# A change to a kernel

A Trainium2 kernel in raw Bass. Each change is traced through the code before it is run; then its result is given, and at the end why.

## The inputs

From the reference program:

~~~python
D_MODEL = 1024
BATCH = 1
SEQ = 512
DEPTH = 2
CHUNK = 64
MEM_LEN = 256
SGU_BLOCK = 128
A_GROUPS = 4
A_WIDTH = D_MODEL // 2
A_GROUP_DIM = A_WIDTH // A_GROUPS
POOL_WINDOWS = (2, 4, 8, 16)
B_WIDTH = D_MODEL // 2
B_GROUP_DIM = B_WIDTH // len(POOL_WINDOWS)
C_WIDTH = D_MODEL
CONV_K = 3
XATTN_HEADS = 4
XATTN_HEAD_DIM = D_MODEL // XATTN_HEADS
D_FF = ((8 * D_MODEL // 3 + 127) // 128) * 128
FFN_CONV_K = 3
LN_EPS = 1e-5
DEEPNORM_ALPHA = (2 * DEPTH) ** 0.25
DEEPNORM_BETA = (8 * DEPTH) ** -0.25
N_EVEN = (DEPTH + 1) // 2
N_ODD = DEPTH // 2
DEPTH_2 = 1
HEAD_DIM = 64
D_RWKV = 512
D_ATT = 512
D_MIX = D_RWKV + D_ATT
N_RWKV_HEADS = D_RWKV // HEAD_DIM
N_ATT_HEADS = D_ATT // HEAD_DIM
LORA_W = 64
LORA_A = 64
N_LEFT_CHUNKS = 8
BAND = (N_LEFT_CHUNKS + 1) * CHUNK
REL_CLIP = 128
N_REL = CHUNK + REL_CLIP
RMS_EPS = 1e-6
GN_EPS = 64e-5
D_SHIFT = 4 * D_RWKV + LORA_W + LORA_A
D_IN = D_SHIFT + 4 * D_ATT
_drawn_inputs = setup_inputs
def setup_inputs(seed=0):
    out = dict(first_inputs(seed))
    for name, value in second_inputs(seed + 1).items():
        if name != "x":
            out[name + "_2"] = value
    return out
def setup_inputs(seed=0):
    import zlib
    import numpy as np
    out = dict(_drawn_inputs(seed))
    spreads = {}
    factors = {'sgu_ln_g': 7.416,
     'sgu_ln_b': 8.0,
     'sgu_b': 2.964,
     'ffn_conv_b': 8.0,
     'b_ada_2': 4.616,
     'w2_2': 5.457,
     'k_k_2': 39.01,
     'k_a_2': 6.187,
     'lnx_g_2': 4.535,
     'lnx_b_2': 26.996,
     'q_norm_g_2': 8.0,
     'k_norm_g_2': 8.0,
     'rel_bias_2': 6.832}
    for name, (base, spread) in spreads.items():
        noise = np.random.default_rng([zlib.crc32(name.encode()), seed]).standard_normal(out[name].shape)
        drawn = base * np.exp(spread * noise) if base else spread * noise
        out[name] = jnp.asarray(drawn.astype(out[name].dtype))
    for name, factor in factors.items():
        out[name] = (out[name] * factor).astype(out[name].dtype)
    return out
~~~

## The kernel

This version passes the check below. Parts that the changes do not touch are left out, as marked.

~~~python
from contextlib import ExitStack
import concourse.bass as bass
from concourse import mybir
F = mybir.dt.float32
FR = mybir.dt.float32r
ALU = mybir.AluOpType
ACT = mybir.ActivationFunctionType
AX = mybir.AxisListType
P = 128
D = 1024
T = 512
DFF = 2816
ALPHA = 4.0 ** 0.25
NR = 4
NH = 5
# ... lines 16 to 31 left out
    def up(self, *names):
        self.n += self.step
        for name in names:
            self.values[name] = self.n
        self.latest[self.engine] = (self.sem, self.n)
        return self.sem, self.step
    def at(self, name):
        return self.sem, 1 if self.counted is None else self.counted[name]
class Banks:
# ... lines 41 to 43 left out
    def take(self, name):
        i = self.idle.pop(0)
        self.former[name], self.holder[i], self.place[name] = self.holder.get(i), name, i
        return self.tiles[i]
    def back(self, *names):
        self.idle += [self.place[name] for name in names]
    def tile(self, name):
        return self.tiles[self.place[name]]
    def vacant(self, name):
        old = self.former[name]
        if old is None or self.counted is None:
            return []
        return [self.counted[old]]
    def empties(self, name, sig, *events):
        got = sig.up(*events)
        self.values[name] = (sig.sem, sig.n)
        return got
def build(nc, I, out):
    with ExitStack() as ctx:
        def sb(name, shape, dt=F):
            return ctx.enter_context(nc.sbuf_tensor(name, shape, dt))
        XR = sb("XR", [P, 4, D])
        RAW = [sb(f"RAW{i}", [P, 2, 512]) for i in range(NR)]
        GB = sb("GB", [P, 2048])
# ... lines 68 to 72 left out
        SCR = sb("SCR", [P, 3136])
        CST = sb("CST", [P, 144])
        VEC = sb("VEC", [P, 384])
        SM = sb("SM", [P, 256])
        with ExitStack() as operands:
            XH, XL = [operands.enter_context(nc.sbuf_tensor(name, [P, 8, T], FR)) for name in ("XH", "XL")]
# ... lines 79 to 82 left out
        VH, VL = [[sb(f"{name}{i}", [P, 2, 512]) for i in range(NH)] for name in ("VH", "VL")]
        LAST = sb("LAST", [P, 4096])
        PS = [ctx.enter_context(nc.psum_tensor(f"ps{i}", [P, 512], F)) for i in range(8)]
# ... lines 86 to 92 stand in the diff
        def semaphore(name):
            if name not in sems:
# ... lines 95 to 97 left out
        for engines in (None, nc):
            latest, sigs = {}, {}
            def sig(name, engine, step=1):
                if name not in sigs:
                    sigs[name] = Sig(semaphore(name), step, engine, latest, counted and counted[0][name])
# ... lines 103 to 109 stand in the diff
                counted = ({k: s.values for k, s in sigs.items()}, ps.values)
            else:
                block = ctx.enter_context(nc.Block())
                block.tensor(runs[0])
                block.vector(runs[1])
                block.scalar(runs[2])
# ... lines 116 to 122 stand in the diff
    stats = SM[:, 64:112].rearrange("p (t j s) -> p t j s", t=4, j=2)
    mv = SM[:, 112:120].rearrange("p (t s) -> p t s", s=2)
    vr, rs = SM[:, 120:124], SM[:, 124:128]
    def big(off, n, a=None):
        v = BIG[:, off:off + n]
        return v if a is None else v.rearrange("p (a b) -> p a b", a=a)
# ... lines 129 to 207 left out
        w_panels(("in2", name), "w_in_2", 4 * j - 3 * (j > 1), n // 128)
    for b in range(2):
# ... lines 210 to 217 stand in the diff
        return RAW[raw_of[i]]
    def halves_of(i):
        return WH[half_of[i]], WL[half_of[i]]
# ... lines 221 to 223 left out
    w_hi, w_lo = sig("w_hi", "A"), sig("w_lo", "V")
    gemm, turn = sig("gemm", "PE"), sig("turn", "PE")
    x_hi, x_lo = sig("x_hi", "A"), sig("x_lo", "V")
    cst_in, vec_in = sig("cst_in", "dma", 16), sig("vec_in", "dma", 16)
    mem_in = [sig(f"mem_in{q}", "dma", 16) for q in range(2)]
    x_in = [sig(f"x_in{i}", "dma", 16) for i in range(5)]
# ... lines 230 to 236 stand in the diff
    ln_v, ln_g = sig("ln_v", "V"), sig("ln_g", "G")
    mix_pe, mix_a, mix_v, mix_g = sig("mix_pe", "PE"), sig("mix_a", "A"), sig("mix_v", "V"), sig("mix_g", "G")
# ... lines 239 to 246 left out
    def hi_to(e, n):
        while made["hi"] < min(n, n_chunks):
            i = made["hi"]
            w = chunks[i][1]
            e.wait_ge(*w_in[raw_of[i]].at(i))
            if before(half_of, i) is not None:
                e.wait_ge(*gemm.at(("used", before(half_of, i))))
            if half_of[i] > 2 and i >= n_out2:
                e.wait_ge(*x_lo.at(("y2", 7)))
            e.activation(halves_of(i)[0][:, :, 0:w], raw(i)[:, :, 0:w], ACT.Copy).then_inc(*w_hi.up(i))
            made["hi"] += 1
    def lo_to(e, n):
        while made["lo"] < min(n, n_chunks):
            i = made["lo"]
            w = chunks[i][1]
            wh, wl = halves_of(i)
            e.wait_ge(*w_hi.at(i))
            e.tensor_tensor(wl[:, :, 0:w], raw(i)[:, :, 0:w], wh[:, :, 0:w].bitcast(F),
                            ALU.subtract).then_inc(*w_lo.up(i))
            made["lo"] += 1
# ... lines 267 to 282 left out
    def mm3(e, o, lh, ll, rh, rl, start, stop):
        e.matmul(o, lh, rh, start=start, stop=False)
        e.matmul(o, lh, rl, start=False, stop=False)
        return e.matmul(o, ll, rh, start=False, stop=stop)
    def xa_x(kt, t):
        return XH[:, kt, 128 * t:128 * t + 128], XL[:, kt, 128 * t:128 * t + 128]
    def gemm_t(e, stage, nm, ntok=T, side=None, ready=None, order=(0, 1, 2, 3)):
        i0 = first[stage]
        bs = [ps.take((stage, m)) for m in range(nm)]
        for c in range(4):
            i = i0 + c
            wh, wl = halves_of(i)
            e.wait_ge(*w_lo.at(i))
            if ready and c == 0:
                for kt in range(2):
                    e.wait_ge(*ready(x_hi, kt))
                    for m in range(nm):
                        ms = slice(128 * m, 128 * m + 128)
                        if kt == 0:
                            for w in ps.vacant((stage, m)):
                                e.wait_ge(*w)
                        e.matmul(bs[m][:, 0:ntok], wh[:, kt, ms], XH[:, kt, 0:ntok], start=kt == 0, stop=False)
                        e.matmul(bs[m][:, 0:ntok], wl[:, kt, ms], XH[:, kt, 0:ntok], start=False, stop=False)
                    e.wait_ge(*ready(x_lo, kt))
                    for m in range(nm):
                        r = e.matmul(bs[m][:, 0:ntok], wh[:, kt, 128 * m:128 * m + 128], XL[:, kt, 0:ntok], start=False,
                                     stop=False)
                r.then_inc(*gemm.up(("used", i)))
                continue
            for m in range(nm):
                if c == 0:
                    for w in ps.vacant((stage, m)):
                        e.wait_ge(*w)
                for k in range(2):
                    kt = 2 * c + k
                    if ready and m == 0:
                        e.wait_ge(*ready(x_lo, kt))
                    ms = slice(128 * m, 128 * m + 128)
                    r = mm3(e, bs[m][:, 0:ntok], wh[:, k, ms], wl[:, k, ms], XH[:, kt, 0:ntok], XL[:, kt, 0:ntok],
                            kt == 0, kt == 7)
                    if kt == 7:
                        r.then_inc(*gemm.up((stage, m), *[("used", i)] * (m == nm - 1)))
                    elif m == nm - 1 and k == 1:
                        r.then_inc(*gemm.up(("used", i)))
                if side and m == 1:
                    side()
            if side:
                side()
        ps.back(*[(stage, m) for m in order[:nm]])
# ... lines 332 to 362 left out
        bs = [ps.take(("kvv", l, n, t)) for t in range(2)]
# ... lines 364 to 393 left out
        i0 = first[stage]
        bs = [ps.take((stage, m)) for m in range(nm)]
        for half in range(2):
# ... lines 397 to 423 left out
    def gemm_n(e, stage, xs, nc4, nt=4, final=None, ready=None, side=None):
        i0 = first[stage]
        bs = [ps.take((stage, t)) for t in range(nt)]
        cut = nc4 - 4 if final else nc4
        def part(c, t):
            i = i0 + c
            wh, wl = halves_of(i)
# ... lines 431 to 469 left out
    def turn_act(e, n, t, hi=XH, halves=(0, 1)):
        for q in halves:
            e.wait_ge(*turn.at((n, t, q)))
            e.activation(hi[:, 4 * q:4 * q + 4, 128 * t:128 * t + 128], k4(ps.tile((n, t, q))[:, :]),
                         ACT.Copy).then_inc(*x_hi.up((n, t, q)))
    def turn_dve(e, n, t, hi=XH, lo=XL, halves=(0, 1)):
        for q in halves:
            e.wait_ge(*x_hi.at((n, t, q)))
            e.tensor_tensor(lo[:, 4 * q:4 * q + 4, 128 * t:128 * t + 128], k4(ps.tile((n, t, q))[:, :]),
                            hi[:, 4 * q:4 * q + 4, 128 * t:128 * t + 128].bitcast(F),
# ... lines 480 to 486 stand in the diff
    vt = big(2048, 2048, 4)
    ca = SM[:, 188:196]
    cc = VEC[:, vcol["c"]:vcol["c"] + 8]
    def x_part(i):
        return slice(i, i + 1) if i < 2 else slice(2 * i - 2, 2 * i)
    def mem_part(q):
        return slice(4 * q, 4 * q + 4)
    def x_hi_act(e, i):
        e.wait_ge(*x_in[i].at("x"))
        e.activation(XH[:, x_part(i), :], xt[:, x_part(i), :], ACT.Copy).then_inc(*x_hi.up(("x", i)))
    def x_lo_dve(e, i):
        e.wait_ge(*x_hi.at(("x", i)))
        e.tensor_tensor(XL[:, x_part(i), :], xt[:, x_part(i), :], XH[:, x_part(i), :].bitcast(F),
                        ALU.subtract).then_inc(*x_lo.up(("x", i)))
    def v0_hi_act(e, k):
        e.wait_ge(*v0_in[k].at("w"))
        e.activation(WH[half_of[0]][:, k, :], RAW[0][:, k, :], ACT.Copy).then_inc(*w_hi.up(("v0", k), *[0] * k))
# ... lines 504 to 509 left out
    def v_pe(e):
        n, i0 = ("ab", "v"), first["ab", "v"]
        bs = [ps.take((n, t)) for t in range(4)]
        for k in range(2):
            xh, xl = [[x[:, k, 128 * t:128 * t + 128] for t in range(4)] for x in (XH, XL)]
            wh, wl = [w[:, k, :] for w in halves_of(i0)]
# ... lines 516 to 529 left out
        for c in range(1, 4):
            wh, wl = halves_of(i0 + c)
# ... lines 532 to 544 left out
        for _ in range(5):
            e.matmul(ps.tiles[7][:, 0:256], zero[:, 0:128], zero, start=True, stop=True)
        v_pe(e)
        keys_pe(e, 0, 0, ready=lambda kt: x_lo.at(("mem", kt // 4)))
        keys_pe(e, 0, 1, 2, 3, 4, 5, 6)
    def start_act(e):
# ... lines 551 to 558 left out
        for q in range(2):
            e.wait_ge(*mem_in[q].at("mem"))
            e.activation(MH[:, mem_part(q), :], memt[:, mem_part(q), :], ACT.Copy).then_inc(*x_hi.up(("mem", q)))
# ... lines 562 to 566 left out
        for n in range(7):
            hi_to(e, first["kvk", 0, n] + NH)
# ... lines 569 to 577 stand in the diff
        for k in range(2):
            x_lo_dve(e, k)
# ... lines 580 to 585 left out
        for q in range(2):
            e.wait_ge(*x_hi.at(("mem", q)))
            e.tensor_tensor(ML[:, mem_part(q), :], memt[:, mem_part(q), :], MH[:, mem_part(q), :].bitcast(F),
                            ALU.subtract).then_inc(*x_lo.up(("mem", q)))
        lo_to(e, 3 + NH)
        for t in range(4):
# ... lines 592 to 594 left out
            if t:
                lo_to(e, 3 + t + NH)
        e.memset(wmT[64:128, :, 0:64], 0.0).then_inc(*mix_v.up("wmT"))
        lo_to(e, first["kvk", 0, 6] + NH)
        e.wait_ge(*vec_in.at("vec"))
        e.wait_ge(*c_a.at("tanh"))
# ... lines 601 to 609 stand in the diff
    def start_pool(e):
        e.wait_ge(*mem_in[1].at("mem"))
        e.dma_start(lg, I["sgu_ln_g"][0].partition_broadcast(P)).then_inc(*mixw_in.up())
        e.dma_start(lb, I["sgu_ln_b"][0].partition_broadcast(P)).then_inc(*mixw_in.up())
        e.dma_start(wmT, I["sgu_w_t"]).then_inc(*mixw_in.up())
        e.dma_start(sgb, I["sgu_b"][0].partition_broadcast(P)).then_inc(*mixw_in.up())
        e.dma_start(pw, I["pool_w"][0].rearrange("g c d -> c g d")).then_inc(*mixw_in.up("mixw"))
        e.dma_start(VEC[:, :], I["vec"]).then_inc(*vec_in.up("vec"))
# ... lines 618 to 638 left out
    def norm_g_dve(e, x, n, t, nstat, g, loaded):
        e.wait_ge(*latest["V"])
        e.bn_aggr(mv[:, t, :], stats[:, t, 0:nstat, :]).then_inc(*ln_v.up((n, t, "aggr")))
        e.wait_ge(*ln_v.at((n, t, "aggr")))
        e.wait_ge(*loaded)
        e.scalar_tensor_tensor(out=x, in0=x, scalar=mv[:, t, 0:1], in1=g, op0=ALU.subtract,
                               op1=ALU.mult).then_inc(*ln_v.up((n, t, "g")))
# ... lines 646 to 928 left out
    def cross_act(e, l, turned):
# ... lines 930 to 969 left out
        def scores(h):
            i = h % 3
            for tp in range(2):
# ... lines 973 to 976 left out
                for t in (2 * tp, 2 * tp + 1):
                    r = e.activation(Pm[i][:, t, :], v[:, t % 2, :], ACT.Exp, scale=0.0625, bias=mx[:, i, t:t + 1],
                                     accum_out=sm[:, i, t:t + 1])
# ... lines 980 to 990 left out
        def values(h):
            for d in range(2):
                e.wait_ge(*xa_pe.at(("pv", l, h, d)))
                e.activation(XH[:, 2 * h + d, :], ps.tile(("pv", l, h, d))[:, :], ACT.Copy).then_inc(
# ... lines 995 to 1003 left out
        for h in range(1, 4):
            if h < 3:
# ... lines 1006 to 1013 stand in the diff
        def keys(h):
            e.wait_ge(*xa_a.at(("kh", l, h)))
            e.tensor_tensor(Kl[h], KT[:, 2 * h:2 * h + 2, :], Kh[h].bitcast(F), ALU.subtract).then_inc(*xa_v.up(("kl", l, h)))
        def memory(h):
            c = slice(256 * h, 256 * h + 256)
            e.wait_ge(*xa_a.at(("vh", l, h, 1)))
            e.tensor_tensor(Vl[:, :, c], VT[:, :, c], Vh[:, :, c].bitcast(F), ALU.subtract).then_inc(
                *xa_v.up(("vl", l, h, 0), ("vl", l, h, 1)))
        def memory_new(n):
            c = slice(256 * n, 256 * n + 256)
            for t in range(2):
                e.wait_ge(*xa_a.at(("vh", l, n, t)))
                e.tensor_tensor(Vl[:, t, c], ps.tile(("kvv", l, n, t))[:, 0:256], Vh[:, t, c].bitcast(F),
                                ALU.subtract).then_inc(*ps.empties(("kvv", l, n, t), xa_v, ("vl", l, n, t)))
# ... lines 1028 to 1079 left out
    mod = SM[:, 148:172]
# ... lines 1081 to 1118 left out
    def ada_gate_dve(e):
        e.wait_ge(*ada_pe.at(5))
        e.tensor_tensor(mod[:, 16:24], VEC[:, vcol["ba"] + 16:vcol["ba"] + 24], ps.tile(("ada", 4))[:, 0:8],
                        ALU.add).then_inc(*ps.empties(("ada", 4), ada_v, ("mod", 5)))
# ... lines 1123 to 1242 left out
        e.tensor_tensor(hT[:, j, :], gc[i], ps.tile((("up", l, nb), i))[:, :], ALU.mult).then_inc(
            *ps.empties((("up", l, nb), i), ffn_v, ("h", l, j)))
# ... lines 1245 to 1252 left out
    def token_sums(e, l, k):
        pair_of, last = token_place(l)
# ... lines 1255 to 1263 left out
        e.tensor_tensor(s3, a11, a21, ALU.subtract).then_inc(*ffn_v.up())
        e.wait_ge(*latest["V"])
        e.tensor_tensor(a21, a21, a22, ALU.subtract).then_inc(*ffn_v.up(("s1", l, k)))
        e.wait_ge(*latest["V"])
        e.tensor_tensor(s2, a21, a11, ALU.subtract).then_inc(*ffn_v.up())
        e.wait_ge(*latest["V"])
        e.tensor_tensor(last, a12, s2, ALU.add).then_inc(*ffn_v.up(("s", l, k)))
    def token_out(e, l, k):
        pair_of, last = token_place(l)
        e.wait_ge(*ffn_v.at(("s", l, k)))
        e.dma_start(d_tok[l][k][:, 0:512], pair_of).then_inc(*tok_out.up())
        e.dma_start(d_tok[l][k][:, 512:768], last).then_inc(*tok_out.up((l, k)))
    def token_in(e, l, i):
        name, k = LOADED[i]
# ... lines 1278 to 1284 stand in the diff
        if name == "B":
            e.wait_ge(*tok_out.at((l, k)))
            e.dma_start(ring[i % 3], d_tok[l][k][:, 0:512]).then_inc(*tok_in[i % 3].up((l, i)))
        else:
            e.wait_ge(*tok_out.at((l, 10)))
            e.dma_start(ring[i % 3][:, 0:256 * pair(k)].rearrange("p (k n) -> p k n", n=256),
                        d_tok[l][2 * k:2 * k + pair(k), :, 512:768].rearrange("k p n -> p k n")).then_inc(
# ... lines 1292 to 1337 left out
        elif name in "BD":
# ... lines 1339 to 1389 left out
    def down_pe(e, l):
        n, i0 = ("ffn", l), first["ffn", l]
# ... lines 1392 to 1397 left out
        def ready(m):
            e.wait_ge(*x_lo.at(("item", l, m)))
        def product(key, m, at, i, k, start, stop):
            wh, wl = halves_of(i)
            xh, xl = operand(m, at)
            return mm3(e, ps.tile(key)[:, :], xh, xl, wh[:, k, :], wl[:, k, :], start, stop)
# ... lines 1404 to 1420 left out
        def part(name, q, u):
            i, m, key = i0 + FAST.index((name, q)), ITEMS.index((name.upper(), q)), ("down", l, {"c": 2, "d": 3, "e": 4}[name], u)
            if u == 0:
                e.wait_ge(*w_lo.at(i))
# ... lines 1425 to 1432 left out
            names = [key] * (q == 5) + [("used", i)] * u
            if names:
                r.then_inc(*gemm.up(*names))
        def behind(t):
# ... lines 1437 to 1442 stand in the diff
        ps.back(("down", l, 2, 0), ("down", l, 2, 1))
        for name in "de":
# ... lines 1445 to 1458 left out
    def down_act(e, l):
        n, i0 = ("ffn", l), first["ffn", l]
# ... lines 1461 to 1466 left out
        for s in range(34):
            if s == 20:
                for u in range(2):
                    e.wait_ge(*gemm.at(("down", l, 1, u)))
                    e.activation(U[u], ps.tile(("down", l, 1, u))[:, :], ACT.Copy).then_inc(
# ... lines 1472 to 1475 left out
        if l == 0:
            hi_to(e, i0 + 36 + NH)
            rows_ln_act(e, n, i0 + 36)
            return
# ... lines 1480 to 1492 stand in the diff
        def x(t, j):
            return XR[:, t, 512 * j:512 * j + 512]
# ... lines 1495 to 1498 left out
        def add(p, t, j):
            key = ("down", l, p, t % 2)
# ... lines 1501 to 1506 stand in the diff
                e.wait_ge(*ln_v.at((n, "x12", u)))
                add(3, t, 1)
                stats_of(t, 1)
            else:
                e.wait_ge(*gemm.at(("down", l, 4, u)))
# ... lines 1512 to 1518 stand in the diff
            item_lo(e, l, m)
        for s in range(34):
            for u in range(2):
# ... lines 1522 to 1529 left out
                if s == 22:
                    e.wait_ge(*ln_v.at((n, "sum", u)))
                    e.wait_ge(*gemm.at(("down", l, 5, u)))
                    e.tensor_tensor(Y[u], ps.tile(("down", l, 5, u))[:, :], U[u], ALU.subtract).then_inc(
# ... lines 1534 to 1565 left out
        row_end(0)
        lo_to(e, i0 + 35 + NH)
        row(1)
        if l:
# ... lines 1570 to 1586 stand in the diff
        turn_dve(e, n, 0)
        row(2)
        turn_dve(e, n, 1)
        lo_to(e, i0 + 37 + NH)
        row_end(2)
# ... lines 1592 to 1595 left out
    s1, ss, rq = SM[:, 172:180], SM[:, 180:184], SM[:, 184:188]
    xn = big(0, 4096, 4)
    rms_a, rms_v, rms_g = sig("rms_a", "A"), sig("rms_v", "V"), sig("rms_g", "G")
    def square_act(e, t):
# ... lines 1600 to 1606 stand in the diff
    def xn_dve(e, t):
        e.wait_ge(*rms_g.at(t))
        e.tensor_scalar(xn[:, t, :], XR[:, t, :], rq[:, t:t + 1], None, ALU.mult).then_inc(*rms_v.up(("xn", t)))
    def rms_pool(e, t):
        e.wait_ge(*rms_a.at(("sq", t)))
        e.tensor_scalar(ss[:, t:t + 1], ss[:, t:t + 1], 1.0 / D, 1e-6, ALU.mult, ALU.add).then_inc(*rms_g.up(("ms", t)))
        e.wait_ge(*rms_g.at(("ms", t)))
        e.tensor_tensor(rq[:, t:t + 1], ss[:, t:t + 1], nhalf[:, 0:1], ALU.pow).then_inc(*rms_g.up(t))
    def early_pool(e):
# ... lines 1616 to 1626 stand in the diff
        return x.rearrange("p (a b) -> p a b", a=4)
    def flat(x):
        return x[:, :, :].rearrange("p a b -> p (a b)")
    h_pe, h_a, h_v = sig("h_pe", "PE"), sig("h_a", "A"), sig("h_v", "V")
    p2_pe, p2_a, p2_v, p2_g = sig("p2_pe", "PE"), sig("p2_a", "A"), sig("p2_v", "V"), sig("p2_g", "G")
# ... lines 1632 to 1634 left out
    cb_in, sm_in = sig("cb_in", "dma", 16), sig("sm_in", "dma", 16)
    hs = [SCR[:, 512 * i:512 * i + 512] for i in range(4)]
    R, K, Vt = v4(B[4]), v4(B[5]), v4(L[0])
    GS = [SCR[:, 1536 + 512 * i:2048 + 512 * i] for i in range(3)]
# ... lines 1639 to 1715 stand in the diff
    Sb = [(L[1] if i < 4 else GB)[:, 512 * (i % 4):512 * (i % 4) + 512] for i in range(8)]
    am, asum = SM[:, 132:140], SM[:, 140:148]
    sq = [[B[4][:, 512 * j:512 * j + 512] for j in range(2)], [L[3][:, 512 * j:512 * j + 512] for j in range(2)]]
    ssq = [SM[:, 220:252], SM[:, 96:128]]
# ... lines 1720 to 1760 left out
                e.tensor_scalar(ssq[i], ssq[i], 1.0 / 64, 1e-6, ALU.mult, ALU.add).then_inc(*at_v.up(("ms", i)))
# ... lines 1762 to 1783 left out
        ready = []
# ... lines 1785 to 1841 left out
    def att_act_run(e):
        def scores(n):
            i = n % 8
            e.wait_ge(*at_v.at(("max", n)))
            for j, k in enumerate((n, n + 1)):
                s = Sb[k % 8][:, 0:128 * (att_of(k)[1] + 1)]
                e.activation(s, s, ACT.Exp, bias=am[:, i + j:i + j + 1],
                             accum_out=asum[:, i + j:i + j + 1]).then_inc(*at_a.up(("e", k)))
# ... lines 1850 to 1858 left out
    def att_dve_run(e):
# ... lines 1860 to 1888 left out
        def values(j):
# ... lines 1890 to 1894 left out
            e.wait_ge(*p2_v.at(("ag", j)))
            e.scalar_tensor_tensor(out=sga[j], in0=sga[j], scalar=0.5, in1=ps.tile(("av", j))[:, :], op0=ALU.mult,
# ... lines 1897 to 1904 stand in the diff
    MU = {"r": 0, "k": 4, "v": 8, "g": 12, "w": 16}
    omu = SM[:, 64:81]
    HOME = {name: [x[:, m, :] for m in range(4)] for name, x in (("r", R), ("k", K), ("v", Vt))}
# ... lines 1908 to 1912 left out
    def shift_act(e, name, m):
        j, key = MU[name] + m, (("in2", name), m)
        e.wait_ge(*p2_v.at("omu"))
# ... lines 1916 to 1918 left out
        e.activation(HOME[name][m], ps.tile(key)[:, :], ACT.Copy, scale=omu[:, j:j + 1]).then_inc(
# ... lines 1920 to 1937 left out
    def bank_before(name, c):
# ... lines 1939 to 1941 left out
        if c == 0 and n and BESIDE[n - 1] not in ROWS:
# ... lines 1943 to 1949 stand in the diff
        next(run)
# ... lines 1951 to 1956 left out
    def silu_act(e, m):
        if m:
            e.wait_ge(*p2_v.at(("gated", m - 1)))
        e.wait_ge(*p2_v.at(("g", m)))
        e.activation(GS[2], GS[m % 2], ACT.Tanh, scale=0.5).then_inc(*p2_a.up(("g", m)))
    def silu_dve(e, m):
        e.wait_ge(*p2_a.at(("g", m)))
        e.scalar_tensor_tensor(out=GS[m % 2], in0=GS[2], scalar=1.0, in1=GS[m % 2], op0=ALU.add,
                               op1=ALU.mult).then_inc(*p2_v.up(("gated", m)))
# ... lines 1966 to 2099 left out
    def prep_pe(e):
# ... lines 2101 to 2105 left out
        def lora(m):
            for half in range(2):
                p = slice(64 * half, 64 * half + 64)
                b = bank(("lora", m, half))
                e.matmul(b[:, :], w2a2[p, 128 * m:128 * m + 128], wd[p, :], start=True, stop=True).then_inc(
# ... lines 2111 to 2116 stand in the diff
        yield
        b = bank("kn")
# ... lines 2119 to 2135 left out
    def prep_act(e):
# ... lines 2137 to 2142 left out
        for mp in range(2):
# ... lines 2144 to 2146 left out
            for m in (2 * mp, 2 * mp + 1):
                for half, dst in ((0, LW), (1, TA)):
                    e.wait_ge(*pr_pe.at(("lora", m, half)))
                    e.activation(dst[:, m, :], ps.tile(("lora", m, half))[:, :], ACT.Tanh, scale=0.5,
                                 bias=hv[:, 4 * half + m:4 * half + m + 1]).then_inc(
# ... lines 2152 to 2155 left out
        for m in range(4):
            e.wait_ge(*pr_a.at(("lora", m, 1)))
            e.activation(X0[:, m, :], TA[:, m, :], ACT.Identity, scale=hka[:, m:m + 1],
                         bias=oka[:, m:m + 1]).then_inc(*pr_a.up(("x0", m)))
# ... lines 2160 to 2255 left out
                e.tensor_tensor(B[2], B[5], B[2], ALU.mult).then_inc(*pr_v.up("kt"))
# ... lines 2257 to 2285 left out
    def b3(key, at=0, n=4):
# ... lines 2287 to 2537 left out
            e.tensor_tensor(Y0[t][pp, 0:256], Y0[t][pp, 0:256], ps.tile(("by", c))[pp, 0:256], ALU.add).then_inc(*st_v.up())
            e.tensor_tensor(Y0[t][pp, 256:512], Y0[t][pp, 256:512], ps.tile(("by", c))[other, 256:512],
                            ALU.add).then_inc(*ps.empties(("by", c), st_v, ("y", c)))
# ... lines 2541 to 2584 left out
                e.tensor_reduce(gs, NV[t].rearrange("p (h n) -> p h n", n=64), AX.X, ALU.add).then_inc(*nm_v.up(("sq", t)))
# ... lines 2586 to 2678 left out
        cs = slice(512 * j, 512 * j + 512)
# ... lines 2680 to 2682 left out
        key, cs = (("out2", j), t), slice(512 * j, 512 * j + 512)
# ... lines 2684 to 2771 left out
    def out_part_pe(e, t, c):
        b = ps.tile((("out2", 0), t)) if c else ps.take((("out2", 0), t))
        i = n_out2 + c
        wh, wl = halves_of(i)
# ... lines 2776 to 2806 left out
    def vector(e):
# ... lines 2808 to 2810 left out
        for l in range(2):
            if l:
                c_dve(e, ("ffn", 0))
                out_ln_dve(e, ("mix", 1))
            cross_dve(e, l, ("mix", l))
# ... lines 2816 to 2822 stand in the diff
        ab_act(e)
        out_ln_act(e, ("mix", 0))
# ... lines 2825 to 2834 left out
    def gpsimd(e):
# ... lines 2836 to 2838 left out
        for l in range(2):
            for name, after, g, b in (("mix", "xa", "ln_xa_g", "ln_xa_b"), ("xa", "ffn", "ln_ffn_g", "ln_ffn_b"),
# ... lines 2841 to 2855 left out
                if (name, l) == ("ffn", 1):
                    early_pool(e)
# ... lines 2858 to 2866 stand in the diff
                    e.wait_ge(*ln_v.at(((name, l), 3)))
                    load_gb(e, (after, k), I[g][k], I[b][k])
# ... lines 2869 to 2916 left out
    up = inputs["ffn_w_up"].reshape(2, 4, 2, P, 2, 11, 256).transpose(0, 5, 1, 3, 2, 4, 6)
# ... lines 2918 to 2935 left out
def constants():
    import numpy as np
    cst = np.zeros((128, 144), np.float32)
# ... lines 2939 to 2944 left out
    cb = np.zeros((128, 1312), np.float32)
# ... lines 2946 to 2952 left out
    cb[:, 640:768] = t[:, None] // 64 == t[None, :] // 64
    for m in range(4):
        for p in range(2):
            cb[64 * p:64 * p + 64, 768 + 8 * m + 2 * m + p] = 1
# ... lines 2957 to 2963 stand in the diff
    from concourse import mybir as _mybir
    from concourse.bass_utils import run_bass_kernel_spmd as _run
    nc = _bacc.Bacc("TRN2", target_bir_lowering=False, num_devices=1)
    arrays, I = {}, {}
    for name in _INS:
        arrays[name] = _np.ascontiguousarray(inputs[name])
    inputs = {name: _np.asarray(a) for name, a in inputs.items()}
    arrays.update(panels_of(inputs))
    arrays["x_t"] = panels(inputs["x"][0].T, T, 0).reshape(4, P, 1024).transpose(1, 0, 2).reshape(P, 8 * T)
    arrays["mem_t"] = panels(inputs["mem"][0].T, 256, 0).transpose(1, 0, 2).reshape(P, 2048)
# ... lines 2974 to 2980 stand in the diff
    o = nc.dram_tensor("out0", (1, 512, 1024), F, kind="ExternalOutput").ap()
    build(nc, I, o)
    r = _run(nc, [arrays], core_ids=[0])
    return r.results[0]["out0"]
~~~

## The check

Each version is built for the chip and then run in the instruction-level simulator with its race detector on. The run must end, and the outputs must be finite and agree with the reference within bounds. A version can fail by a data race, a semaphore race, a deadlock, NaN or inf, wrong values, a read of memory that it has not written, or a refusal by the build. The simulator fills memory that was never written with NaN and refuses most reads of bytes that still belong to an earlier tile.

## Change 1, to the kernel above

~~~diff
--- before.py
+++ after.py
@@ -86,7 +86,6 @@
         d_x = nc.dram_tensor("spill_x", (P, 4096), F, kind="Internal").ap()
         d_g = nc.dram_tensor("spill_g", (P, 2048), F, kind="Internal").ap()
         d_b = nc.dram_tensor("spill_b", (P, 2048), F, kind="Internal").ap()
-        d_rel = nc.dram_tensor("rel_padded", (8, 384), F, kind="Internal").ap()
         d_sum = [nc.dram_tensor(f"weight_sums{l}", (11, P, 4, 512), F, kind="Internal").ap() for l in range(2)]
         d_tok = [nc.dram_tensor(f"token_sums{l}", (11, P, 768), F, kind="Internal").ap() for l in range(2)]
         sems = {}
@@ -103,7 +102,7 @@
                 return sigs[name]
             ps = Banks(PS, counted and counted[1])
             runs = programs(nc, I, out, sig, ps, latest, XR, XH, XL, RAW, WH, WL, VH, VL, MH, ML, GB, BIG, BIGR, LATE, LATER, LAST, SCR, SCRR,
-                            CST, VEC, SM, d_x, d_g, d_b, d_rel, d_sum, d_tok)
+                            CST, VEC, SM, d_x, d_g, d_b, d_sum, d_tok)
             if engines is None:
                 for run in runs:
                     run(blank)
@@ -116,7 +115,7 @@
                 block.gpsimd(runs[3])
                 block.sync(runs[4])
 def programs(nc, I, out, sig, ps, latest, XR, XH, XL, RAW, WH, WL, VH, VL, MH, ML, GB, BIG, BIGR, LATE, LATER, LAST, SCR, SCRR, CST,
-             VEC, SM, d_x, d_g, d_b, d_rel, d_sum, d_tok):
+             VEC, SM, d_x, d_g, d_b, d_sum, d_tok):
     ident = CST[:, 0:128]
     invc = CST[:, 128:144]
     nhalf = SM[:, 0:32]
@@ -210,8 +209,9 @@
         w_panels(("out2", b), "w_out_2", 4 * b)
     n_chunks = len(chunks)
     n_in2, n_out2 = first["in2", "k"], first["out2", 0]
-    raw_of = [i % NR for i in range(n_in2)] + [i % 3 for i in range(n_chunks - n_in2)]
-    half_of = [(i + 1) % NH for i in range(n_in2)] + [i % 3 for i in range(n_out2 - n_in2)] + [0, 1, 2, 0, 1, 3, 4, 2]
+    raw_of = [i % NR for i in range(n_in2 + 4)] + [i % 3 for i in range(4, n_chunks - n_in2)]
+    half_of = [(i + 1) % NH for i in range(n_in2)] + [(n_in2 + j + 4) % NH for j in range(4)]
+    half_of += [i % 3 for i in range(4, n_out2 - n_in2)] + [0, 1, 2, 0, 1, 3, 4, 2]
     def before(places, i):
         return max((j for j in range(i) if places[j] == places[i]), default=None)
     def raw(i):
@@ -230,7 +230,7 @@
     v0_in = [sig(f"v0_in{k}", "dma", 16) for k in range(2)]
     xr_in = sig("xr_in", "dma", 16)
     gb_in, mixw_in = sig("gb_in", "dma", 16), sig("mixw_in", "dma", 16)
-    rel_in, rel_out, early_in = [sig(n, "dma", 16) for n in ("rel_in", "rel_out", "early_in")]
+    early_in, bias_in = sig("early_in", "dma", 16), sig("bias_in", "dma", 16)
     ada_in = [sig(f"ada_in{i}", "dma", 16) for i in range(4)]
     kv_out = sig("kv_out", "A")
     start_v = sig("start_v", "V")
@@ -480,7 +480,6 @@
                             ALU.subtract).then_inc(*ps.empties((n, t, q), x_lo, (n, t, q)))
     xt, memt, zero = big(0, 4096, 8), big(7264, 2048, 8), big(9312, 256)
     KT, VT = late(0, 2048, 8), late(2048, 2048, 2)
-    rp = big(11500, 384)[0:8, :]
     wmT = big(9824, 512, 4)
     lg, lb = SCR[:, 0:512], SCR[:, 512:1024]
     sgb, pw = big(10336, 512, 4), big(10848, 512, 4)
@@ -569,9 +568,6 @@
             keys_act(e, 0, n)
         e.wait_ge(*vec_in.at("vec"))
         e.activation(ca, cc, ACT.Tanh, scale=0.5).then_inc(*c_a.up("tanh"))
-        e.dma_start(rp[:, 127:319], I["rel_rev"]).then_inc(*rel_in.up("rel"))
-        e.wait_ge(*start_v.at("rel"))
-        e.dma_start(d_rel, rp).then_inc(*rel_out.up("rel"))
     def start_dve(e):
         e.memset(zero, 0.0).then_inc(*start_v.up("zero"))
         e.memset(nhalf, -0.5).then_inc(*start_v.up("nhalf"))
@@ -601,9 +597,6 @@
         e.tensor_scalar(ca, ca, 0.5, 0.5, ALU.mult, ALU.add).then_inc(*start_v.up("half"))
         e.wait_ge(*start_v.at("half"))
         e.tensor_tensor(ca, ca, cc, ALU.mult).then_inc(*start_v.up("silu"))
-        e.wait_ge(*rel_in.at("rel"))
-        e.tensor_copy(rp[:, 0:127], rp[:, 127:128].broadcast_to([8, 127])).then_inc(*start_v.up())
-        e.tensor_copy(rp[:, 319:384], rp[:, 318:319].broadcast_to([8, 65])).then_inc(*start_v.up("rel"))
     def load_gb(e, name, g, b):
         e.dma_start(GB[:, 0:D], g.partition_broadcast(P)).then_inc(*gb_in.up())
         e.dma_start(GB[:, 1024:1024 + D], b.partition_broadcast(P)).then_inc(*gb_in.up(name))
@@ -1006,8 +999,6 @@
                 turns(h + 1)
             values(h)
     def cross_dve(e, l, turned):
-        if l == 0:
-            e.wait_ge(*rel_out.at("rel"))
         lo_to(e, first["kvk", l, 6 if l else 7] + 1)
         turn_dve(e, turned, 2)
         turn_dve(e, turned, 3)
@@ -1278,7 +1269,6 @@
         if i >= 3:
             e.wait_ge(*x_lo.at(("item", l, ITEMS.index(LOADED[i - 3]))))
         elif l == 0:
-            e.wait_ge(*rel_out.at("rel"))
             e.wait_ge(*xa_pe.at(("pv", 0, 3, 1)))
         else:
             e.wait_ge(*xa_pe.at(("pv", 1, 3, 1)))
@@ -1437,6 +1427,8 @@
             if l == 0:
                 e.wait_ge(*ln_v.at((n, t)))
                 turn_pe(e, n, t)
+            elif t:
+                h_turn_pe(e, 0)
         for q in range(6):
             for u in range(2):
                 part("c", q, u)
@@ -1480,13 +1472,10 @@
         hi_to(e, n_in2)
         square_act(e, 0)
         xn_act(e, 0)
+        hi_to(e, n_in2 + 1)
+        square_act(e, 1)
         hi_to(e, n_in2 + 2)
-        square_act(e, 1)
-        square_act(e, 2)
-        for m in (0, 1, 3):
-            bias_act(e, m)
         xn_act(e, 1)
-        square_act(e, 3)
     def down_dve(e, l):
         n, i0 = ("ffn", l), first["ffn", l]
         limit = n_in2 if l else n_chunks
@@ -1501,6 +1490,9 @@
             e.tensor_tensor(x(t, j), x(t, j), ps.tile(key)[:, :], ALU.add).then_inc(*ps.empties(key, ln_v, (n, t, j)))
             e.wait_ge(*ln_v.at((n, t, j)))
         def row(t):
+            row_in(t)
+            norm_g_dve(e, XR[:, t, :], n, t, 2, GB[:, 0:1024], gb_in.at(n))
+        def row_in(t):
             u = t % 2
             if t < 2:
                 e.wait_ge(*gemm.at(("down", l, 3, u)))
@@ -1512,7 +1504,6 @@
                 e.wait_ge(*ln_v.at((n, "x21", u)))
                 add(4, t, 0)
                 stats_of(t, 0)
-            norm_g_dve(e, XR[:, t, :], n, t, 2, GB[:, 0:1024], gb_in.at(n))
         def row_end(t):
             norm_b_dve(e, XR[:, t, :], n, t, GB[:, 1024:2048])
         for m in (4, 5, 6, 7):
@@ -1570,17 +1561,28 @@
             e.wait_ge(*ada_v.at(("mod", 3)))
             e.scalar_tensor_tensor(out=s1, in0=mod[:, 8:16], scalar=1.0, in1=VEC[:, vcol["ng"]:vcol["ng"] + 8],
                                    op0=ALU.add, op1=ALU.mult).then_inc(*rms_v.up("s1"))
-            for t in range(2, 4):
-                row(t)
-                if t == 2:
-                    row_end(1)
-                else:
-                    bias_dve(e, 2)
-                    ada_gate_dve(e)
-                row_end(t)
+            row_end(1)
             lo_to(e, n_in2 + 1)
+            row(2)
+            lo_to(e, n_in2 + 2)
+            row_in(3)
+            ada_gate_dve(e)
+            h_low_dve(e, 0, 0)
+            norm_g_dve(e, XR[:, 3, :], n, 3, 2, GB[:, 0:1024], gb_in.at(n))
+            row_end(2)
+            h_low_dve(e, 0, 1)
+            row_end(3)
+            lo_to(e, n_in2 + 3)
             xn_dve(e, 2)
+            h_low_dve(e, 0, 2)
             xn_dve(e, 3)
+            h_low_dve(e, 0, 3)
+            lo_to(e, n_in2 + 4)
+            for j in range(4):
+                h_affine_dve(e, 1, 2 * j)
+                if j:
+                    h_low_dve(e, 1, j - 1)
+            h_low_dve(e, 1, 3)
             return
         lo_to(e, i0 + 36 + NH)
         row_end(1)
@@ -1600,7 +1602,7 @@
         e.wait_ge(*ln_v.at((("ffn", 1), t)))
         if t:
             e.wait_ge(*rms_a.at(("sq", t - 1)))
-        e.activation(SCR[:, 0:1024], XR[:, t, :], ACT.Square, accum_out=ss[:, t:t + 1]).then_inc(*rms_a.up(("sq", t)))
+        e.activation(big(4096, 1024), XR[:, t, :], ACT.Square, accum_out=ss[:, t:t + 1]).then_inc(*rms_a.up(("sq", t)))
     def xn_act(e, t):
         e.wait_ge(*rms_g.at(t))
         e.activation(xn[:, t, :], XR[:, t, :], ACT.Copy, scale=rq[:, t:t + 1]).then_inc(*rms_a.up(("xn", t)))
@@ -1616,11 +1618,7 @@
         e.wait_ge(*gemm.at(("used", first["ffn", 1] + 3)))
         e.wait_ge(*x_lo.at(("item", 1, ITEMS.index(("D", 3)))))
         e.dma_start(w2a2[0:64, :], I["w2_2"][0]).then_inc(*early_in.up())
-        e.dma_start(w2a2[64:128, :], I["a2_2"][0]).then_inc(*early_in.up())
-        e.wait_ge(*rel_out.at("rel"))
-        e.dma_start(L[3].rearrange("p (h k) -> p h k", h=8),
-                    bass.AP(tensor=d_rel.tensor, offset=0, ap=[[1, 128], [384, 8], [1, 256]])).then_inc(*early_in.up())
-        e.dma_start(exch, I["cstd"]).then_inc(*early_in.up("early"))
+        e.dma_start(w2a2[64:128, :], I["a2_2"][0]).then_inc(*early_in.up("early"))
     B = [big(2048 * i, 2048) for i in range(6)]
     L = [late(2048 * i, 2048) for i in range(4)]
     def v4(x):
@@ -1639,77 +1637,94 @@
     wd, w2a2 = L[2][:, 0:512], L[2][:, 512:1024]
     qtok, ktok = [L[3][:, 512 * t:512 * t + 512] for t in range(4)], [VL[3 + t // 2][:, t % 2, :] for t in range(4)]
     va, sga = ktok, [L[0][:, 0:512], L[0][:, 512:1024], RAW[3][:, 0, :], RAW[3][:, 1, :]]
-    exch = SCR[:, 2600:2728]
     def bias(h, at, to):
         return flat(VH[3 + h // 4])[:, 256 * (h % 4) + at:256 * (h % 4) + to]
+    def h_bank(half, j):
+        return ps.tile(("h", half, j))[:, :].rearrange("p (k n) -> p k n", k=2)
+    def h_turn_pe(e, t):
+        half = t // 2
+        if t % 2 == 0:
+            for j in range(4):
+                ps.take(("h", half, j))
+        e.wait_ge(*(rms_a if t < 2 else rms_v).at(("xn", t)))
+        for k in range(8):
+            if t % 2 == 0 and k % 2 == 0:
+                for w in ps.vacant(("h", half, k // 2)):
+                    e.wait_ge(*w)
+            r = e.transpose(h_bank(half, k // 2)[:, k % 2, 128 * (t % 2):128 * (t % 2) + 128], xn[:, t, 128 * k:128 * k + 128], ident)
+            if t % 2 and k % 2:
+                r.then_inc(*h_pe.up((half, k // 2)))
+        if t % 2:
+            ps.back(*[("h", half, j) for j in range(4)])
     def h_rows_pe(e):
-        e.wait_ge(*early_in.at("early"))
-        for m in range(4):
-            b = ps.take(("bias", m))
-            for w in ps.vacant(("bias", m)):
-                e.wait_ge(*w)
-            e.matmul(b[:, :], exch, L[3][:, 512 * m:512 * m + 512], start=True, stop=True).then_inc(*p2_pe.up(("bias", m)))
-        ps.back(*[("bias", m) for m in range(4)])
         ada_gate_pe(e)
-        for k in range(8):
-            ps.take(("h", k))
-        again = {(1, 7): 6, (3, 7): 10}
-        for t in range(4):
-            e.wait_ge(*(rms_a if t < 2 else rms_v).at(("xn", t)))
-            for k in range(8):
-                if t == 0:
-                    for w in ps.vacant(("h", k)):
-                        e.wait_ge(*w)
-                for _ in range(1 + again.get((t, k), 0)):
-                    r = e.transpose(ps.tile(("h", k))[:, 128 * t:128 * t + 128], xn[:, t, 128 * k:128 * k + 128], ident)
-                if t == 3:
-                    r.then_inc(*h_pe.up(k))
-        ps.back(*[("h", k) for k in range(8)])
-    def bias_act(e, m):
-        e.wait_ge(*p2_pe.at(("bias", m)))
-        e.activation(VH[3 + m // 2][:, m % 2, :], ps.tile(("bias", m))[:, :], ACT.Copy).then_inc(
-            *ps.empties(("bias", m), p2_a, ("bias", m)))
-    def bias_dve(e, m):
-        e.wait_ge(*p2_pe.at(("bias", m)))
-        e.tensor_copy(VH[3 + m // 2][:, m % 2, :], ps.tile(("bias", m))[:, :]).then_inc(
-            *ps.empties(("bias", m), p2_v, ("bias", m)))
+        h_turn_pe(e, 1)
+        n, i0 = ("in2", "k"), n_in2
+        bs = [ps.take((n, m)) for m in range(4)]
+        for half in range(2):
+            cs = slice(256 * half, 256 * half + 256)
+            for c in range(4):
+                wh, wl = halves_of(i0 + c)
+                if half == 0:
+                    e.wait_ge(*w_lo.at(i0 + c))
+                e.wait_ge(*x_lo.at(("h2", half, c)))
+                for m in range(4):
+                    if half == 0 and c == 0:
+                        for w in ps.vacant((n, m)):
+                            e.wait_ge(*w)
+                    ms = slice(128 * m, 128 * m + 128)
+                    for k in range(2):
+                        kt = 2 * c + k
+                        r = mm3(e, bs[m][:, cs], wh[:, k, ms], wl[:, k, ms], XH[:, kt, cs], XL[:, kt, cs], kt == 0, kt == 7)
+                    if half and c == 3:
+                        r.then_inc(*gemm.up((n, m), *[("used", i0 + c)] * (m == 3)))
+                if half and c < 3:
+                    r.then_inc(*gemm.up(("used", i0 + c)))
+                if half == 0 and c >= 2:
+                    h_turn_pe(e, c)
+        ps.back(*[(n, m) for m in range(4)])
+    def h_pair(j):
+        return hs[j].rearrange("p (k n) -> p k n", k=2)
+    def h_affine_act(e, half, k):
+        j = k // 2
+        e.wait_ge(*h_pe.at((half, j)))
+        if half:
+            e.wait_ge(*x_lo.at(("h2", 0, j)))
+            e.wait_ge(*h_v.at(2 * j))
+        r = e.activation(h_pair(j)[:, k % 2, :], h_bank(half, j)[:, k % 2, :], ACT.Identity, scale=s1[:, k:k + 1], bias=mod[:, k:k + 1])
+        if half or k % 2:
+            r.then_inc(*ps.empties(("h", half, j), h_a, (half, k)))
+        else:
+            r.then_inc(*h_a.up((half, k)))
+    def h_affine_dve(e, half, k):
+        j = k // 2
+        e.wait_ge(*h_pe.at((half, j)))
+        e.wait_ge(*x_lo.at(("h2", 0, j)))
+        e.tensor_scalar(h_pair(j)[:, k % 2, :], h_bank(half, j)[:, k % 2, :], s1[:, k:k + 1], mod[:, k:k + 1], ALU.mult,
+                        ALU.add).then_inc(*h_v.up(k))
+    def h_high_act(e, half, j):
+        e.wait_ge(*h_a.at((half, 2 * j + 1)))
+        e.activation(XH[:, 2 * j:2 * j + 2, 256 * half:256 * half + 256], h_pair(j), ACT.Copy).then_inc(*x_hi.up(("h2", half, j)))
+    def h_low_dve(e, half, j):
+        o = slice(256 * half, 256 * half + 256)
+        e.wait_ge(*x_hi.at(("h2", half, j)))
+        e.tensor_tensor(XL[:, 2 * j:2 * j + 2, o], h_pair(j), XH[:, 2 * j:2 * j + 2, o].bitcast(F),
+                        ALU.subtract).then_inc(*x_lo.up(("h2", half, j)))
     def h_rows_act(e):
+        e.wait_ge(*rms_v.at("s1"))
+        for j in range(4):
+            h_affine_act(e, 0, 2 * j)
+            h_affine_act(e, 0, 2 * j + 1)
+            h_high_act(e, 0, j)
+            if j == 0:
+                hi_to(e, n_in2 + 3)
+            if j in (1, 2):
+                square_act(e, j + 1)
+        hi_to(e, n_in2 + 4)
         e.dma_start(d_x, XR[:, :, :].rearrange("p a b -> p (a b)")).then_inc(*spx.up("x"))
-        e.wait_ge(*rms_v.at("s1"))
-        def affine(k):
-            e.wait_ge(*h_pe.at(k))
-            if k >= 4:
-                e.wait_ge(*x_lo.at(("h2", k - 4)))
-            e.activation(hs[k % 4], ps.tile(("h", k))[:, :], ACT.Identity, scale=s1[:, k:k + 1],
-                         bias=mod[:, k:k + 1]).then_inc(*ps.empties(("h", k), h_a, k))
-        for k in range(8):
-            if k % 2 == 0:
-                affine(k + 1)
-            e.wait_ge(*(h_a if k % 2 else h_v).at(k))
-            e.activation(XH[:, k, :], hs[k % 4], ACT.Copy).then_inc(*x_hi.up(("h2", k)))
-            if k == 1:
-                hi_to(e, n_in2 + 3)
-    def h_rows_dve(e):
-        def low(k):
-            e.wait_ge(*x_hi.at(("h2", k)))
-            e.tensor_tensor(XL[:, k, :], hs[k % 4], XH[:, k, :].bitcast(F), ALU.subtract).then_inc(*x_lo.up(("h2", k)))
-        e.wait_ge(*rel_out.at("rel"))
-        e.wait_ge(*rms_v.at("s1"))
-        e.wait_ge(*rms_a.at(("sq", 3)))
-        def affine(k):
-            e.wait_ge(*h_pe.at(k))
-            if k >= 4:
-                e.wait_ge(*x_lo.at(("h2", k - 4)))
-            e.tensor_scalar(hs[k % 4], ps.tile(("h", k))[:, :], s1[:, k:k + 1], mod[:, k:k + 1], ALU.mult,
-                            ALU.add).then_inc(*ps.empties(("h", k), h_v, k))
-        affine(0)
-        affine(2)
-        for k in range(8):
-            low(k)
-            if k in (0, 2):
-                affine(k + 4)
-            if k in (1, 3):
-                lo_to(e, n_in2 + 2 + k // 2)
+        for j in range(4):
+            h_affine_act(e, 1, 2 * j + 1)
+            h_high_act(e, 1, j)
     qTa, kTa = v4(B[4]), v4(L[3])
     xr = XR[:, :, :].rearrange("p a b -> p (a b)")
     PTa = [v4(xr[:, 2048 * i:2048 * i + 2048]) for i in range(2)]
@@ -1897,8 +1912,10 @@
                                    op1=ALU.mult).then_inc(*ps.empties(("av", j), at_v, ("y", j)))
         yield from att_turns(scores, normed, nothing, values)
     def mask_pool(e):
-        e.wait_ge(*p2_a.at(("bias", 3)))
-        e.wait_ge(*p2_v.at(("bias", 2)))
+        e.wait_ge(*gemm.at(("used", n_in2 + 3)))
+        for i in range(2):
+            e.dma_start(VH[3 + i][:, :, :], I["bias_t"].rearrange("p (i a n) -> p i a n", i=2, a=2)[:, i]).then_inc(*bias_in.up(i))
+        e.wait_ge(*bias_in.at(1))
         for i in range(2):
             e.memset(VH[3 + i][0:64, :, :].rearrange("p a (b k) -> p (a b) k", k=256)[:, :, 192:256],
                      -1e30).then_inc(*p2_g.up("bias"))
@@ -1943,7 +1960,6 @@
             return BESIDE[n - 1], 3
         return None
     def dense_pe(e, run, norm, late, closing):
-        gemm_t(e, ("in2", "k"), 4, ready=lambda x, kt: x.at(("h2", kt)))
         gemm_c(e, ("in2", "w"), 1)
         sums = key_sums_pe(e)
         next(sums)
@@ -2111,6 +2127,7 @@
                     *pr_pe.up(("lora", m, half)))
                 ps.back(("lora", m, half))
         yield
+        e.wait_ge(*early_in.at("early"))
         e.wait_ge(*p2_a.at("wd"))
         lora(0)
         lora(1)
@@ -2816,7 +2833,6 @@
             out_ln_dve(e, ("xa", l))
             up_dve(e, l, ("xa", l))
             down_dve(e, l)
-        h_rows_dve(e)
         second_dve(e)
     def scalar(e):
         start_act(e)
@@ -2858,9 +2874,10 @@
                 last = (name, l) == ("ffn", 1)
                 for t in range(4):
                     norm_pool(e, (name, l), t)
-                    if last and t != 1:
-                        rms_pool(e, max(t - 1, 0))
+                    if last and t < 2:
+                        rms_pool(e, t)
                 if last:
+                    rms_pool(e, 2)
                     rms_pool(e, 3)
                 k = l + (after == "mix")
                 if k < 2:
@@ -2957,7 +2974,11 @@
             cb[2 * m + p, 800 + 128 * m + 64 * p:800 + 128 * m + 64 * p + 64] = 1
     cc = np.ones(512, np.float32)
     cc[0::64] = 0
-    return {"cst": cst, "cstb": cb, "cstc": cc, "cstd": np.ascontiguousarray(np.eye(128, dtype=np.float32)[::-1])}
+    return {"cst": cst, "cstb": cb, "cstc": cc}
+def bias_of(rel):
+    import numpy as np
+    places = np.clip(191 + np.arange(128)[:, None] - np.arange(256)[None, :], 0, 191)
+    return np.ascontiguousarray(rel[:, places].transpose(1, 0, 2).reshape(128, 2048))
 def kernel(**inputs):
     import numpy as _np
     import concourse.bacc as _bacc
@@ -2974,7 +2995,7 @@
     arrays.update({name: _np.ascontiguousarray(arrays[name]) for name in ("x_t", "mem_t")})
     arrays["sgu_w_t"] = _np.ascontiguousarray(inputs["sgu_w"][0].transpose(2, 0, 1))
     arrays["vec"] = columns_of(inputs)
-    arrays["rel_rev"] = _np.ascontiguousarray(inputs["rel_bias_2"][0, :, ::-1])
+    arrays["bias_t"] = bias_of(inputs["rel_bias_2"][0])
     arrays.update(constants())
     for name, a in arrays.items():
         I[name] = nc.dram_tensor(name, a.shape, _mybir.dt.from_np(a.dtype), kind="ExternalInput").ap()
~~~

### Trace

1. The hunks in order.
- `d_rel`, `rp`, the `rel_*` semaphores, their DMAs and DVE pad copies go. `bias_in` arrives.
- `raw_of`/`half_of` for the first four in2 chunks go to `% NR` and `% NH`.
- Three `rel_out` waits go (cross_dve, token_in, early_pool).
- `behind(1)` for l=1 transposes row tile 0. down_act and down_dve are re-ordered.
- Squares move from SCR 0:1024 to BIG 4096:5120.
- `h_rows_*` is rewritten into 256-token halves, with banks ("h", half, j) and stage ("in2","k") inside it.
- mask_pool loads `bias_t` into VH[3], VH[4]. The `early` wait moves to prep_pe. The Pool order of rms changes. The host builds `bias_of`.

2. List lengths. `raw_of`: (n_in2+4)+(n_chunks-n_in2-4) = n_chunks. `half_of`: n_in2+4+(n_out2-n_in2-4)+8, the same total as before. Chunk n_in2+j takes slot (n_in2+j+4)%5. The earlier holders by (i+1)%5 are n_in2-2, n_in2-1, n_in2-5 and n_in2-4. `hi_to` waits `gemm.at(("used", before(...)))` for each, so no live half is overwritten.

3. Do the bias values survive? Old: L[3][p,h,k] = rp[h,p+k], and the exchange flips p, giving rp[h,127-q+k] = rel_rev[k-q] = rel[191+q-k], with edges padded by rel[191] and rel[0]. New: `clip(191 + q - k, 0, 191)`. At q=0,k=255 this gives 0, at q=127,k=0 it gives 191. Column 256h+k splits as i=h//4, a and n, matching `bias(h, at, to)`. Both sides of the DMA are [128,2,512]. Equal values.

4. Who guards VH[3], VH[4]? In2 k chunks now use slots 3 and 4. mask_pool waits `gemm.at(("used", n_in2 + 3))`, raised on the last k matmul. The Trainium skill says matmuls complete in program order, so all k reads are over. `bias_in.at(1)` is 32, which needs both DMAs complete. The memset follows and raises p2_g "bias". Closed.

5. PSUM banks. `h_turn_pe(0)` takes four during down; the k stage takes four after h half 0 is given back. Half 0 banks are appended last to the idle list, so k gets the other four and ("h",1,j) gets the half 0 banks. Does half 1 overwrite unread data? `vacant` waits for the empties raised by `h_affine_act(0, 2j+1)`, after both ACT reads. Closed. Whether four are idle at `behind(1)` lies in omitted lines; the lines shown give back p=2 before "de", and p=3 plus p=4 need only four.

6. Half 1 has DVE reading columns of k=2j and ACT of 2j+1 in one bank. The skill warns that even read against read collides. `h_affine_act` with half waits `h_v.at(2 * j)`, so ACT starts after DVE is done, and only ACT raises the empties. `h_pe (1,j)` comes at t=3, after PE has finished that bank. No collision.

7. Accumulation: half 1 starts at kt==0 on columns 256:512, clearing bits of the bank. Columns 0:256 had ended at kt==7 of half 0, so nothing more accumulates there, and data remain. Sums keep their values.

8. Buffers. hs[j] for half 1: ACT and DVE wait `x_lo.at(("h2", 0, j))`, the last reader. `h_high_act(1,j)` reads both parts: its own by h_a, the DVE part through the earlier h_v wait on ACT. XH half 0 is overwritten only after h_pe(0,j), raised behind all down matmuls. Half 1 columns are disjoint from those the half 0 k products read.

9. Squares write BIG 4096:5120 at row 0 of down. Row work on ACT comes after the 34-step item loop; xn already overwrites BIG 0:1024 there. Homes of U, Y and the ring are in omitted lines, so overlap there stays undecided. Squares among themselves wait on sq t-1. hs starting earlier in SCR has the same limit on what is shown.

10. Deadlock, first trips. ACT: sq0, xn0, then chunk n_in2 waits used n_in2-2. PE before that needs only xn0 and banks freed through row(1). DVE has row(1), row_end(1), `lo_to(n_in2+1)`, so it waits on ACT, which waits on PE. No cycle. Pool: norm0, rms0, norm1, rms1, norm2, norm3, rms2, rms3; rms1 needs sq1, which needs row_end(1), already issued.

11. Middle trip. DVE row_in(3), gate, h_low(0,0) needs x_hi, from h_pe(0,0), from xn1, from rms1. ACT j=0 needs s1 and h_pe(0,0). sq2 comes after high(0,1) and needs row_end(2), which DVE issues before h_low(0,1). sq3 comes after high(0,2) and needs row_end(3), before xn_dve(2). rms2 follows norm3, which needs the row 3 aggr, before row_end(2). All advance.

12. Last trip. PE c=2 needs h_low(0,2), then transposes tile 2 after xn2. c=3 needs h_low(0,3) and `lo_to(n_in2+4)`, fed by ACT `hi_to(n_in2+4)` with slot holder n_in2-4 long used. Tile 3 follows, then DVE affine 0, ACT affine 1, and so on. It ends.

13. Removed waits: the rel ones guarded only rp, which is gone. The old `rms_a.at(("sq", 3))` on DVE is implied by rms_g 3 before xn_dve(3). w2a2 readers in prep_pe now wait `early` themselves. The d_x spill is issued by ACT after sq3, which waited for row 3. mod bias reads stand behind rms_v "s1", as the affine always needed.

14. Weighing: no fault was followed to an end. The riskiest new access is the two-engine read of ("h",1,j), closed by `e.wait_ge(*h_v.at(2 * j))`. What remains is the new square area beside buffers whose placement is omitted. The forecast is a pass.

Verdict before the run: it passes the check (chance of passing: 77 in 100).

### Result

The version passed the check. It also gave the right result on a Trainium2 chip.

## Why change 1 passed

A near version failed with a semaphore race:

~~~text
SemaphoreRace: Pool (I-17835) waits for semaphore $125 bias_in >= 16, which can be met by Pool (I-17832) (incremented it to 16) and also by Pool (I-17833) (incremented it to 32): on hardware the wait may pass after either.
~~~

From that version to this one:

~~~diff
--- before.py
+++ after.py
@@ -1916,6 +1916,6 @@
         for i in range(2):
             e.dma_start(VH[3 + i][:, :, :], I["bias_t"].rearrange("p (i a n) -> p i a n", i=2, a=2)[:, i]).then_inc(*bias_in.up(i))
+        e.wait_ge(*bias_in.at(1))
         for i in range(2):
-            e.wait_ge(*bias_in.at(i))
             e.memset(VH[3 + i][0:64, :, :].rearrange("p a (b k) -> p (a b) k", k=256)[:, :, 192:256],
                      -1e30).then_inc(*p2_g.up("bias"))
~~~

The place that could most easily have broken is the new bias load in `mask_pool`. Two DMAs are issued one after the other into `VH[3 + i]`, and both raise `bias_in`, each by 16. The Trainium skill (DMA: Bandwidth & Descriptors) states that two in-flight DMAs sharing a semaphore can fill each other's count, so only the full total shows that both have landed.

`e.wait_ge(*bias_in.at(1))` waits for 32 ahead of both memsets, and 32 needs both increments complete.

The near version had `e.wait_ge(*bias_in.at(i))` inside the loop. At i = 0 that asks for 16, and the message names exactly this: `bias_in >= 16` can be met by Pool I-17832 or Pool I-17833. The first memset could then write -1e30 into `VH[3]` while its DMA was still landing, which could overwrite the mask. That effect on a chip is not run.

The same hunk has a second guard, `e.wait_ge(*gemm.at(("used", n_in2 + 3)))`. It holds the loads until the last k matmul of the stage. In the two-engine bank read, `e.wait_ge(*h_v.at(2 * j))` keeps ACT behind DVE.

The trace in hindsight. The forecast was right. Step 4 decided it: it computed 32 and said this "needs both DMAs complete". It did not test why a wait of 16 would fail, and the final step ranked the h bank read as riskiest.

One statement is unsupported: step 4's "In2 k chunks now use slots 3 and 4". The four chunks take every slot except (n_in2+3)%5, and `n_in2` is not printed. The wait covers either case. Two statements are false. Step 1 counts three removed `rel_out` waits, but the diff removes four: the old `h_rows_dve` had one as well. Step 13 says that the rel waits guarded only `rp`, but the one in `early_pool` also ordered the read of `d_rel` behind its write; it could go because that read is gone too. Neither changes the forecast.

Steps 5 and 9 rested on left-out lines for the idle banks at `behind(1)` and for the homes of `U`, `Y` and the ring beside BIG 4096:5120. The passing run with the race detector found no conflict there, and the chip result was right.

To carry over. When a change issues several DMAs that raise one semaphore, check that the first consumer's wait counts every increment that is ordered neither after that wait nor after the increments it counts, since a wait for an earlier partial count can be met by such a later DMA.
